# A change to a kernel

A Trainium2 kernel in Tile. Each change is traced through the code before it is run; then its result is given, and at the end why.

## The inputs

From the reference program:

~~~python
D_MODEL = 1024
BATCH = 1
SEQ = 512
DEPTH = 2
GRID_W = 64
CTX_LEN = 256
N_MIXERS = 3
CHUNK = 128
NORM_EPS = 1e-6
RET_HEADS = 4
RET_QK_DIM = 256
RET_V_DIM = 512
RET_QK_WIDTH = RET_HEADS * RET_QK_DIM
RET_WIDTH = RET_HEADS * RET_V_DIM
ROPE_BASE = 10000.0
GM_WIDTH = 2 * D_MODEL
GM_GROUPS = 8
RW_HEAD = 64
RW_WIDTH = D_MODEL
RW_HEADS = RW_WIDTH // RW_HEAD
RW_LORA = 64
RW_LNX_EPS = 64e-5
N_RET = len(range(0, DEPTH, N_MIXERS))
N_GM = len(range(1, DEPTH, N_MIXERS))
N_RW = len(range(2, DEPTH, N_MIXERS))
kernel_name = 'hybrid_retention_gmlp_rwkv7_prefix_dit'
F32 = jnp.float32
~~~

The reference program's inputs, by name, type and shape:

~~~text
x: float32 [1, 512, 1024]
c: float32 [1, 1024]
ctx: float32 [1, 256, 1024]
c_ctx: float32 [1024]
ada_w: float32 [2, 1024, 3072]
ada_b: float32 [2, 3072]
norm_g: float32 [2, 1024]
final_g: float32 [1024]
ret_w_in: float32 [1, 1024, 6144]
ret_decay: float32 [1, 2, 4]
ret_w_out: float32 [1, 2048, 1024]
gm_w_in: float32 [1, 1024, 6144]
gm_vnorm_g: float32 [1, 2048]
gm_w_s: float32 [1, 8, 128, 128]
gm_b_s: float32 [1, 8, 128]
gm_w_out: float32 [1, 2048, 1024]
rw_mu: float32 [0, 6, 1024]
rw_w_rkvg: float32 [0, 4, 1024, 1024]
rw_w0: float32 [0, 2, 1024]
rw_w1: float32 [0, 2, 1024, 64]
rw_w2: float32 [0, 2, 64, 1024]
rw_a0: float32 [0, 2, 1024]
rw_a1: float32 [0, 2, 1024, 64]
rw_a2: float32 [0, 2, 64, 1024]
rw_k_k: float32 [0, 1024]
rw_k_a: float32 [0, 1024]
rw_r_k: float32 [0, 16, 64]
rw_lnx_g: float32 [0, 1024]
rw_lnx_b: float32 [0, 1024]
rw_w_out: float32 [0, 1024, 1024]
~~~

## The kernel

This version passes the check below. Parts that the changes do not touch are left out, as marked.

~~~python
from contextlib import ExitStack
import concourse.bass as bass
import concourse.tile as tile
from concourse import mybir
from concourse._compat import with_exitstack
F32 = mybir.dt.float32
F32R = mybir.dt.float32r
AF = mybir.ActivationFunctionType
ALU = mybir.AluOpType
AX = mybir.AxisListType
P = 128
D = 1024
KT = D // P
SEQ = 512
CTX = 256
HEADS = 4
NT = SEQ // P
NC_T = CTX // P
NK = NT + NC_T
EPS = 1e-6
XW = SEQ + (NT - 1) * P
CW = SEQ + (NC_T - 1) * P
TW = XW + CW
HS = 256
N_WARM = 10
NOSYNC = mybir.DependencyInfo(mybir.DependencyClass.NoSync, mybir.DependencyReason.DATA)
def f32(ap):
    return ap.bitcast(F32)
class Queue:
    def __init__(self, tc, engine):
        self.tc, self.engine, self.kept, self.pinned = tc, engine, False, False
        self.last = self.recent = None
    def fence(self):
        self.last = self.recent
    def __getattr__(self, name):
        op = getattr(self.engine, name)
        def call(*args, **kw):
            made = op(*args, **kw)
            ins = getattr(made, "ins", made)
            before = self.recent if self.pinned else self.last
            if before is not None:
                self.tc.add_manual_dep(ins, before.name, NOSYNC, reason="order of the text")
            self.recent = ins
            if self.kept:
                self.last = ins
            return made
        return call
@with_exitstack
def hybrid_kernel(ctx, tc, xT_d, cT_d, cv_d, sv_d, rows_d, ada0_d, adag_d, w_d, rope_d, dec_d, ws_d, id_d, out_d):
    nc = tc.nc
    pe, act, dve, sp = (Queue(tc, e) for e in (nc.tensor, nc.scalar, nc.vector, nc.sync))
    sb = ctx.enter_context(tc.tile_pool(name="sb", bufs=1))
    ps = ctx.enter_context(tc.tile_pool(name="ps", bufs=8, space=bass.MemoryType.PSUM))
    dram = ctx.enter_context(tc.tile_pool(name="dram", bufs=1, space=bass.MemoryType.DRAM))
    def st(shape, tag, dt=F32, bufs=1, name=None):
        return sb.tile(shape, dt, tag=tag, name=name or tag, bufs=bufs)
    T2 = 11
    HL = 4
    def lay(sizes, bufs=1):
        for tag, n in sizes.items():
            st([P, n // 4], tag, name="lay", bufs=bufs)
    lay({"ones": 512, "sv": 448, "ident": 512, "eps": 4, "cpad": 1024, "root": 4, "lg": 32, "gs0": 64, "sh0": 64,
         "sq0": 16, "sq1": 16, "sq2": 16, "rs0": 1024, "rs1": 1024, "rs2": 1024, "shb": 16, "gate0": 32, "gs1": 32,
         "sh1": 32, "shs": 16, "la": 32, "lb": 32, "lc": 32, "sum0": 16, "sum1": 16, "bns": 768, "mv": 32, "rv": 16})
# ... lines 65 to 68 left out
    lay({"s0": 4096, "s2": 4096, "s3": 4096, "rope": 4096, "w6": 4096, "g2": 4096, "hl0": 8320})
    lay({"t2": 2048}, T2)
    lay({"hl1": 8320, "hl2": 8320, "hl3": 8320})
    lay({"w0": 4096, "w1": 4096, "w2": 4096, "w3": 4096, "w7": 4096, "g0": 4096, "g1": 4096, "dec": 4 * TW})
    hls = [0]
    def hl_tile(moves=False):
        i = hls[0] % HL
        hls[0] += 1
        t = st([P, 2080], f"hl{i}", F32R, name="hl")
        o = 32 if moves != (i % 2 == 1) else 0
        return t[:, o:o + 2048].rearrange("p (a n) -> p a n", a=2)
    def t2(name, shape=(P, 512), dt=F32):
        return st(list(shape), "t2", dt, bufs=T2, name=name)
    def pt(shape=(P, 512), tag="ps"):
        return ps.tile(list(shape), F32, tag=tag, name="pst", bufs=6 if tag == "ps" else 2)
    mm = pe.matmul
    def mm3(out, l, r, first, last):
        (lh, ll), (rh, rl) = l, r
        mm(out, ll, rh, start=first, stop=False, skip_group_check=True)
        mm(out, lh, rl, start=False, stop=False, skip_group_check=True)
        mm(out, lh, rh, start=False, stop=last, skip_group_check=True)
    def split(hl, src, late=None):
        h, l = hl
        act.copy(h, src)
        low = lambda: dve.tensor_tensor(l, src, f32(h), ALU.subtract)
        if late is None:
            low()
        else:
            late.append(low)
    def spill(dst, src):
        nc.gpsimd.dma_start(dst, src)
    def load(dst, src):
        sp.dma_start(dst, src)
    USES = {"B11": ("11",), "B12": ("12",), "T1": ("12", "11"), "T2": ("22", "11"), "B21": ("21",), "T3": ("22", "12"),
            "B22": ("22",), "T4": ("21", "11")}
    AT = {"B11": "11", "B12": "12", "T1": "11", "T2": "11", "B21": "21", "T3": "12", "B22": "22", "T4": "21"}
    WITH = {"B11": "A11", "B21": "A12", "T1": "S1", "T2": "S2", "B22": "S4", "T3": "S3", "T4": "A22"}
    PAIRED = ("B11", "B21", "T1", "T2", "B22", "T3", "T4")
    SINGLE = ("B11", "T1", "T2", "B21", "T3", "B22", "T4")
    class Stream:
        def __init__(self):
            self.items, self.loads, self.raws, self.left, self.tiles = [], [], {}, {}, {}
            self.free, self.stage, self.done, self.sent, self.at = [], 0, 0, 0, -1
            self.gate = self.limit = self.cap = None
            self.summed = set()
        def quad(self, q, names, place=None):
            for name in names:
                self.item(q, name, place)
        def item(self, q, name, place=None):
            self.items.append((q, name, USES[name], AT[name], place))
        def single(self, q, name="plain"):
            self.items.append((q, name, ("w",), "w", None))
        def load(self, key, slots, stage, parts):
            self.loads.append((key, slots, stage, parts))
        def pump_n(self, n):
            self.cap = self.sent + n
            self.pump()
        def pump(self):
            while self.sent < (self.cap or len(self.loads)):
# ... lines 128 to 132 left out
                r = st([P, 1024], ok[0], name="raw")
                for dst, src in parts:
                    load(dst(r), src)
                self.raws[key] = r
                self.left[key] = [ok[0], sum(it[0] == key[0] and key[1] in it[2] for it in self.items)]
# ... lines 138 to 154 left out
        def begin(self):
            q, name, uses, at, place = self.items[self.done]
            self.pump()
            r, hl = self.raws[q, at], hl_tile()
            self.tiles[self.done] = hl
            self.done += 1
            return hl, r, lambda: self.drop(q, uses)
        def sum(self, n):
            if n >= len(self.items) or n in self.summed:
                return
            q, name, uses, at, place = self.items[n]
            if name[0] not in ("T", "gated") or any((q, u) not in self.raws for u in uses):
                return
            self.summed.add(n)
            raw = lambda u: self.raws[q, u]
            r = raw(at)
            if name[0] == "gated":
                g = self.gate[:, name[1]:name[1] + 512].unsqueeze(1).to_broadcast([P, 2, 512])
                rr = r.rearrange("p (e n) -> p e n", e=2)
                dve.tensor_tensor(rr, rr, g, ALU.mult)
            else:
                dve.tensor_tensor(r, raw(uses[0]), raw(uses[1]), ALU.subtract)
        def drop(self, q, uses):
            for u in uses:
                e = self.left[q, u]
                e[1] -= 1
                if not e[1]:
                    self.free.append(e[0])
            self.pump()
        def get(self, ahead=2):
            self.at += 1
            self.upto(self.at + 1 + ahead)
            return self.tiles.pop(self.at)
    Q = Stream()
    W = [f"w{i}" for i in range(7)]
    Q.free += W + ["g0"]
    def narrow_parts(a, b, kh):
        return [(lambda r, s=s: r[:, s * 512:s * 512 + 512], w_d[t][:, kh * 512:kh * 512 + 512]) for s, t in enumerate((a, b))]
    def wide_parts(base, kh, nh):
        return [(lambda r, c=c: r[:, c * 512:c * 512 + 512].rearrange("p (k n) -> p k n", k=2),
                 w_d[base + 2 * kh + c].rearrange("p (k n) -> p k n", k=2)[:, :, nh * HS:nh * HS + HS]) for c in range(2)]
    def parts_of(q, u):
        kind, i = q[0], q[1]
        kh, nh = int(u[0]) - 1, int(u[1]) - 1
        if kind == "kq":
            b = 16 * i + (0 if nh else 2)
            return narrow_parts(b, b + 1, kh)
        if kind == "vz":
            return wide_parts(16 * i + (8 if nh else 4), kh, q[2])
        if kind == "v1":
            return wide_parts(64 + 4 * i, kh, nh)
        return narrow_parts(80 + 2 * i + nh, 96 + 2 * i + nh, kh)
    RAWS = ("11", "12", "22", "21")
    QUADS = (("kq", 0), ("vz", 0, 0), ("vz", 0, 1), ("vz", 1, 0), ("vz", 1, 1), ("kq", 1), ("vz", 2, 0), ("vz", 2, 1),
             ("kq", 2), ("vz", 3, 0), ("kq", 3), ("vz", 3, 1))
    PLAIN = ("B11", "B12", "B21", "B22")
# ... lines 211 to 224 left out
    PROJECTED = len(Q.items)
    def place_at(tag):
        return lambda: st([P, 2, 1024], tag, F32R, name="hl_e")
# ... lines 228 to 237 left out
    def add_out(p, js=range(4)):
        for j in js:
            q = ("o", 4 * p + j)
            h = j // 2 * 512
            Q.single(q, ("gated", h) if p == 3 else "plain")
            Q.load((q, "w"), W, 2, [(lambda r, e=e: r[:, 512 * e:512 * e + 512], w_d[112 + 4 * p + 2 * (j % 2) + e][:, h:h + 512])
                                    for e in range(2)])
    UZ = 8
# ... lines 246 to 253 left out
    A = {}
    def op(key):
        A[key] = st([P, 2, 4, HS], "o" + key, F32R)
    def keep(key, src, ks=(0, 4)):
        k = slice(*ks)
        split((A[key][:, 0, k, :], A[key][:, 1, k, :]), src[:, k, :])
    inside, inside_t = [], []
    def between_modes():
        pr = pt((P, P))
        mm(pr, ones, ones, start=True, stop=True)
    def features(bank, a, w, fresh, ks=range(4)):
        for kt in ks:
            if kt == 3 and inside:
                inside.pop(0)()
            r = (a[:, 0, kt, :], a[:, 1, kt, :])
            for s in range(2):
                o = s * 512 + kt * P
                mm3(bank[:, s * HS:s * HS + HS], (w[:, 0, o:o + P], w[:, 1, o:o + P]), r, fresh and kt == 0 and s == 0, kt == 3)
    def features_first(bank, a, w, fresh, kt):
        rh, rl = a[:, 0, kt, :], a[:, 1, kt, :]
        for m, r in ((0, rh), (1, rh), (0, rl)):
            for s in range(2):
                o = s * 512 + kt * P
                first = fresh and kt == 0 and (m, s) == (0, 0) and r is rh
                mm(bank[:, s * HS:s * HS + HS], w[:, m, o:o + P], r, start=first, stop=kt == 3, skip_group_check=True)
    def tokens(bank, a, w, fresh, ks=range(4)):
        for kt in ks:
            if kt == 1 and inside_t:
                inside_t.pop(0)()
            r = (w[:, 0, kt * HS:kt * HS + HS], w[:, 1, kt * HS:kt * HS + HS])
            for t in range(2):
                l = (a[:, 0, kt, t * P:t * P + P], a[:, 1, kt, t * P:t * P + P])
                mm3(bank[:, t * HS:t * HS + HS], l, r, fresh and kt == 0 and t == 0, kt == 3)
    class Product:
        def __init__(self, product, done, side=None, z="tm"):
            self.product, self.done, self.side, self.z_tag, self.s = product, done, side, z, {}
        def snap(self, key, bank):
            t = self.s[key] = t2("snap")
            act.copy(t, bank)
        def plus(self, key, bank, name):
            t = self.s.pop(key)
            dve.tensor_tensor(t, bank, t, ALU.add)
            self.done(name, t)
        def beside(self, name, w):
            if self.side is None:
                return
            if name == "B11":
                self.c = pt()
                self.product(self.c, self.side[:, :, 0:4, :], w, True)
            else:
                self.product(self.c, self.side[:, :, 4:8, :], w, False)
                self.done("c", self.c)
        def run(self, name, w):
            if name == "B11":
                self.x = pt()
            elif name == "B21":
                self.y = pt(tag="tm")
            elif name == "T1":
                self.z = pt(tag=self.z_tag)
            bank = getattr(self, {"B21": "y", "T1": "z", "B22": "z"}.get(name, "x"))
            self.product(bank, A[WITH[name]], w, name in ("B11", "B21", "T1"))
# ... lines 315 to 328 left out
            if name in ("B11", "B21"):
                self.beside(name, w)
    pe.kept = True
    ones = st([P, P], "ones")
    dve.memset(ones, 1.0)
    sv = st([P, 112], "sv")
    cv = st([P, KT, 2], "cv")
    ident = st([P, P], "ident")
    eps = st([P, 1], "eps")
    dve.memset(eps, EPS)
    xq = {(t, g): st([P, 4, HS], f"s{2 * t + g}", name="xq") for t in range(2) for g in range(2)}
    cq = [st([P, 4, HS], f"g{2 + g}", name="cq") for g in range(2)]
    def load_x(t):
        for g in range(2):
            load(xq[t, g], xT_d[:, 4 * g:4 * g + 4, t * HS:t * HS + HS])
    ada_w = {}
    ADA_AT = ("oS1", "oS2", "oS4", "oA22", "oS1", "oS2", "oS4", ("w7", "g1"))
    def ada0_load(kb):
        at = ADA_AT[kb]
        if type(at) is str:
            whole = st([P, 2, 1024], at, name="ada_w")
            ada_w[kb] = [whole[:, c] for c in range(2)]
        else:
            ada_w[kb] = [st([P, 1024], tag, name="ada_w") for tag in at]
        for c in range(2):
            load(ada_w[kb][c], ada0_d[2 * kb + c])
    nc.scalar.dma_start(cv, cv_d)
    nc.scalar.dma_start(ident, id_d)
    load_x(0)
    load(sv, sv_d)
# ... lines 359 to 364 left out
    for kb in (2, 3):
        ada0_load(kb)
    warm = pt()
    def fill(n):
        for i in range(n):
            mm(warm[:, :P], ones, ones, start=True, stop=True, skip_group_check=True)
    fill(N_WARM)
    adab0 = sv[:, 0:32].rearrange("p (s k r) -> p s k r", s=2, r=2)
# ... lines 373 to 379 left out
    dve.memset(cpad, 0.0)
    act.kept = dve.kept = True
    root = st([P, 1], "root")
    act.activation(root, eps, AF.Silu)
# ... lines 384 to 407 left out
    def half_rows(src, g, t):
        for i in range(2):
            pq = pt()
            for k in range(4):
                pe.transpose(pq[:, k * P:k * P + P], src[:, k, i * P:i * P + P], ident)
            if i == 0:
                act.activation(t2("junk0"), pq, AF.Square, scale=1.0 / 32.0, accum_out=sq[t][:, g, 0:1])
            else:
                dve.bn_stats(bnx[:, t, g, :], pq)
    def inverse(t, then=None):
        s, mv = sq[t], mvx[:, t, :]
        dve.bn_aggr(mv, bnx[:, t, :, :])
        dve.scalar_tensor_tensor(s[:, 1, 1:2], mv[:, 0:1], mv[:, 0:1], mv[:, 1:2], ALU.mult, ALU.add)
        dve.tensor_tensor(s[:, 1, 0:1], s[:, 0, 0:1], s[:, 1, 0:1], ALU.add)
        act.activation(s[:, 1, :], s[:, 1, :], AF.Sqrt, bias=eps, scale=1.0)
        if then:
            then()
        dve.reciprocal(s[:, 1, :], s[:, 1, :])
    def spread(t):
        pr = pt((P, HS), tag="tm")
        for i in range(2):
            mm(pr[:, i * P:i * P + P], sq[t][:, 1, i:i + 1].to_broadcast([P, P]), ident, start=True, stop=True)
        return pr
    def copied(pr, name):
        rs = st([P, HS], name)
        act.copy(rs, pr)
        return rs
    def ada0_mm(kb):
        pa = pt((P, HS), tag="tm")
        rows = ada_w.pop(kb)
        for k in range(KT):
            j = k % 4
            mm(pa[32 * j:32 * j + 32, :], cpad[:, k, :], rows[k // 4][:, j * HS:j * HS + HS], start=(k < 4), stop=(k >= 4))
        e = t2("adae", (P, HS))
        act.copy(e, pa)
        return e
    def ada0_cols(kb, e):
        pq = pt((P, HS), tag="tm")
        for b in range(2):
            pe.transpose(pq[:, b * P:b * P + P], e[:, b * P:b * P + P], ident)
        s = st([P, 2, 2], "ada_s", bufs=2)
        v = pq.rearrange("p (b g r) -> p b r g", b=2, g=4)
        dve.tensor_reduce(s, v[:, :, 0:2, :], axis=AX.X, op=ALU.add)
        dve.tensor_tensor(gs0[:, kb, :], s[:, 0, :], adab0[:, 1, kb, :], ALU.add)
        dve.tensor_tensor(sh0[:, kb, :], s[:, 1, :], adab0[:, 0, kb, :], ALU.add)
        dve.scalar_tensor_tensor(gs0[:, kb, :], gs0[:, kb, :], 1.0, g0[:, kb, :], ALU.add, ALU.mult)
    hc = st([P, 2, KT, HS], "hc", F32R)
    def shifted(f, b, h, l):
        act.activation(h, f, AF.Identity, bias=b, scale=1.0)
        dve.scalar_tensor_tensor(l, f, b, f32(h), ALU.add, ALU.subtract)
    rope = st([P, 2, SEQ], "rope")
    q_d = [[dram.tile([P, 512], F32, name=f"q{h}{t}", tag=f"q{h}{t}") for t in range(2)] for h in range(HEADS)]
    k_d = [[dram.tile([P, 512], F32, name=f"k{h}{t}", tag=f"k{h}{t}") for t in range(2)] for h in range(HEADS)]
    kc_d = [dram.tile([P, 512], F32, name=f"kc{h}", tag=f"kc{h}") for h in range(HEADS)]
    v_d = [[dram.tile([P, 2, 512], F32, name=f"v{h}{t}", tag=f"v{h}{t}") for t in range(2)] for h in range(HEADS)]
    vc_d = [dram.tile([P, 2, 512], F32, name=f"vc{h}", tag=f"vc{h}") for h in range(HEADS)]
    z_d = [[dram.tile([P, 2, 512], F32, name=f"z{h}{t}", tag=f"z{h}{t}") for t in range(2)] for h in range(HEADS)]
    def settled(c):
        t = t2("snap")
        act.copy(t, c)
        return t
    later = []
    def kq_done(h):
        def done(name, c):
            later.append(lambda: kq_finish(h, name, c))
        return done
    def kq_finish(h, name, c):
        if name == "c":
            spill(kc_d[h], c if h == 0 else settled(c))
            return
        th, dst = int(name[0]) - 1, (k_d, q_d)[int(name[1]) - 1]
        sl = slice(th * HS, th * HS + HS)
        two = lambda x: x.rearrange("p (m t) -> p m t", m=2)
        a, b = t2("rope_a"), t2("rope_b")
        for x, w in ((a, 0), (b, 1)):
            dve.tensor_tensor(two(x), two(c), rope[:, w, sl].unsqueeze(1).to_broadcast([P, 2, HS]), ALU.mult)
        dve.tensor_tensor(a[:, 0:HS], a[:, 0:HS], b[:, HS:], ALU.subtract)
        dve.tensor_tensor(a[:, HS:], a[:, HS:], b[:, 0:HS], ALU.add)
        spill(dst[h][th], a)
    def vz_done(h, fh):
        fs = slice(fh * HS, fh * HS + HS)
        def done(name, c):
            if name in ("11", "21", "c"):
                dst = vc_d[h] if name == "c" else v_d[h][int(name[0]) - 1]
                s = c if name == "11" else settled(c)
                spill(dst[:, :, fs], s.rearrange("p (t n) -> p t n", t=2))
                return
            act.activation(c, c, AF.Silu)
            spill(z_d[h][int(name[0]) - 1][:, :, fs], c.rearrange("p (t n) -> p t n", t=2))
        return done
    def project(q):
        if q[0] == "kq":
            return Product(features, kq_done(q[1]), hc)
        return Product(tokens, vz_done(q[1], q[2]), hc)
    f11, f12, f21, f22 = xq[0, 0], xq[0, 1], xq[1, 0], xq[1, 1]
    rs = {}
    NAMES = (("A11", "A12"), ("A21", "A22"))
    AT_S3 = {"A21": "oS3"}
    def come(*what, then=None):
        made = []
        for kb, th in what:
            g, k = divmod(kb, 4)
            r = th // 2
            if r:
                f, h, l = cq[g][:, k, :], hc[:, 0, kb, :], hc[:, 1, kb, :]
            else:
                name = NAMES[th][g]
                if k == 0:
                    A[name] = st([P, 2, 4, HS], AT_S3.get(name, "o" + name), F32R)
                f, h, l = xq[th, g][:, k, :], A[name][:, 0, k, :], A[name][:, 1, k, :]
            dve.scalar_tensor_tensor(f, f, gs0[:, kb, r:r + 1], rs[th], ALU.mult, ALU.mult)
            made.append((f, sh0[:, kb, r:r + 1], h, l))
        if then:
            then()
        for f, b, h, l in made:
            act.activation(h, f, AF.Identity, bias=b, scale=1.0)
        for f, b, h, l in made:
            dve.scalar_tensor_tensor(l, f, b, f32(h), ALU.add, ALU.subtract)
    w0, bank = {}, {}
    def plain(kb, th, nhs=range(2), product=None):
        g = kb // 4
        for nh in nhs:
            if th == 0 and kb % 4 == 0:
                w0[g, nh] = Q.get(ahead=0)
        if th == 2:
            if kb == 0:
                bank["c"] = pt()
            features(bank["c"], hc[:, :, 4 * g:4 * g + 4, :], w0[g, 0], g == 0, (kb % 4,))
            return
        for nh in nhs:
            if kb == 0:
                bank[th, nh] = pt()
            if product:
                product(bank[th, nh], A[NAMES[th][g]], w0[g, nh], g == 0, kb % 4)
            else:
                features(bank[th, nh], A[NAMES[th][g]], w0[g, nh], g == 0, (kb % 4,))
    def cut(tile, k0, k1):
        hl, r, done = tile
        at = lambda x: x.rearrange("p (s k n) -> p s k n", s=2, k=4)[:, :, k0:k1, :]
        h, l = at(hl[:, 0, :]), at(hl[:, 1, :])
        def low():
            dve.tensor_tensor(l, at(r), f32(h), ALU.subtract)
            if k1 == 4:
                done()
        act.copy(h, at(r))
        return low
    half_rows(xq[0, 0], 0, 0)
    fill(2)
    half_rows(xq[0, 1], 1, 0)
    inverse(0)
    es = ada0_mm(0)
    fill(4)
    half_rows(xq[1, 0], 0, 1)
    rs[0] = copied(spread(0), "rs0")
    ada0_cols(0, es)
    w11 = Q.begin()
    def rest_of_x():
        half_rows(xq[1, 1], 1, 1)
        cut(w11, 0, 1)()
    come((0, 0), then=rest_of_x)
    fill(6)
    inverse(1, cut(w11, 1, 2))
    plain(0, 0, (0,), features_first)
    w12 = Q.begin()
    cut(w12, 0, 1)()
    es = ada0_mm(1)
    rs[1] = pr = spread(1)
    come((0, 1), then=lambda: ada0_cols(1, es))
    rs[1] = copied(pr, "rs1")
    plain(0, 0, (1,))
    plain(0, 1, (0,), features_first)
    plain(0, 1, (1,), features_first)
    come((1, 0), (1, 1))
    for w, k0, k1 in ((w12, 1, 2), (w11, 2, 4)):
        cut(w, k0, k1)()
    ada0_load(4)
    Q.pump_n(2)
    for g in range(2):
        load(cq[g], cT_d[:, 4 * g:4 * g + 4, :])
    ada0_load(5)
    plain(1, 0, (0,), features_first)
    es = ada0_mm(2)
    ada0_load(6)
    ada0_load(7)
    load(rope, rope_d)
    plain(1, 1, (0,))
    ada0_cols(2, es)
    come((2, 0), (2, 1))
    cut(w12, 2, 4)()
    plain(1, 0, (1,))
    plain(1, 1, (1,))
    es = ada0_mm(3)
    shb = st([P, 4], "shb")
    plain_done = kq_done(0)
    held = {}
    def hold(*keys):
        for key in keys:
            i = len(held)
            if i % 2 == 0:
                two = st([P, 2, 512], f"g{1 + i // 2}", name="held")
            else:
                two = held[i - 1]
            held[i] = two
            act.copy(two[:, i % 2, :], bank[key])
            plain_done(key if key == "c" else f"{key[0] + 1}{key[1] + 1}", two[:, i % 2, :])
    CTX_COME = {4: (0, 1, 2), 5: (3, 4), 6: (5, 6, 7)}
    CTX_PLAIN = {5: (0, 1, 2), 6: (3, 4), 7: (5, 6, 7)}
    for kb in range(2, 8):
        if kb == 3:
            Q.upto(3)
        plain(kb, 0)
        if kb + 1 < 8:
            ada0_cols(kb + 1, es)
            come((kb + 1, 0), (kb + 1, 1))
        if kb == 3:
            half_rows(cq[0], 0, 2)
        if kb in (3, 7):
            Q.upto({3: 4, 7: 6}[kb])
        plain(kb, 1)
        if kb + 2 < 8:
            es = ada0_mm(kb + 2)
        if kb == 2:
            Q.cap = None
            Q.pump()
        if kb == 3:
            half_rows(cq[1], 1, 2)
            inverse(2)
        if kb == 4:
            rs[2] = copied(spread(2), "rs2")
        come(*((k, 2) for k in CTX_COME.get(kb, ())))
        if kb == 6:
            Q.upto(5)
        if kb == 7:
            hold((0, 0), (0, 1), (1, 0), (1, 1))
            op("S1")
            dve.tensor_tensor(f22, f21, f22, ALU.add)
            dve.tensor_tensor(shb, sh0[:, 0:4, 0], sh0[:, 4:8, 0], ALU.add)
            for k in range(4):
                shifted(f22[:, k, :], shb[:, k:k + 1], A["S1"][:, 0, k, :], A["S1"][:, 1, k, :])
        for k in CTX_PLAIN.get(kb, ()):
            plain(k, 2)
    hold("c")
    Q.limit = PROJECTED
    act.kept = dve.kept = False
    def sum_s2():
        op("S2")
        dve.tensor_tensor(f22, f22, f11, ALU.subtract)
        for k in range(4):
            shifted(f22[:, k, :], sh0[:, 4 + k, 0:1], A["S2"][:, 0, k, :], A["S2"][:, 1, k, :])
    def sum_s4():
        op("S4")
        dve.tensor_tensor(f12, f12, f22, ALU.subtract)
        keep("S4", f12)
    def sum_s3():
        op("S3")
        dve.tensor_tensor(f11, f11, f21, ALU.subtract)
        keep("S3", f11)
    spot = [0]
    def bg_raw(tags):
        spot[0] += 1
        return st([P, 1024], tags[spot[0] % len(tags)], name="bg")
    def ada_piece(i, tag, tags):
        a = st([P, D], tag, name="ada_a")
        rows = []
        for k in range(KT + 1):
            if k < KT:
                rows.append(bg_raw(tags))
                load(rows[k], adag_d[8 * i + k])
            if k == 0:
                yield None
                continue
            r, c = rows[k - 1], cpad[:, k - 1, 0:1]
            if k == 1:
                dve.tensor_scalar(a, r, c, None, ALU.mult)
            else:
                dve.scalar_tensor_tensor(a, r, c, a, ALU.mult, ALU.add)
            yield None
        yield a
    def columns(a, dst):
        pr = pt(tag="tm")
        for j in range(2):
            mm(pr[32 * j:32 * j + 32, :], ones[:, 0:32], a[:, j * 512:j * 512 + 512], start=True, stop=True)
        e = t2("cole")
        act.copy(e[0:64, :], pr[0:64, :])
        yield
        pq = pt((P, 4, 64), tag="tm")
        for b in range(4):
            pe.transpose(pq[:, b, :], e[0:64, b * P:b * P + P], ident[0:64, 0:64])
        v = pq.rearrange("p b (j r) -> p r j b", r=32)
        dve.tensor_copy(dst.rearrange("p (j b) -> p j b", j=2), v[:, 0, :, :])
    gate0 = st([P, KT], "gate0")
    gs1 = st([P, KT], "gs1")
    sh1 = st([P, KT], "sh1")
    shs = st([P, 4], "shs")
    def background():
        for i in range(4):
            a = None
            for a in ada_piece(i, *(("g1", ("g2", "g3")) if i < 3 else ("oA22", ("w2", "w3")))):
                if a is None:
                    yield
            yield
            if i == 0:
                yield from columns(a, gate0)
                dve.tensor_tensor(gate0, gate0, gateb0, ALU.add)
            elif i == 1:
                yield from columns(a, sh1)
                dve.tensor_tensor(sh1, sh1, adab1[:, 0, :], ALU.add)
                dve.tensor_tensor(shs, sh1[:, 0:4], sh1[:, 4:8], ALU.add)
            elif i == 2:
                yield from columns(a, gs1)
                dve.tensor_tensor(gs1, gs1, adab1[:, 1, :], ALU.add)
                dve.scalar_tensor_tensor(gs1, gs1, 1.0, g1, ALU.add, ALU.mult)
            else:
                gb = st([P, D], "g1", name="gateb1")
                load(gb, rows_d[0:1, :].partition_broadcast(P))
                yield
                yield
                yield
                for j in range(2):
                    pr = pt(tag="tm")
                    mm(pr, ones, a[:, j * 512:j * 512 + 512], start=True, stop=True)
                    dve.tensor_tensor(gb[:, j * 512:j * 512 + 512], pr, gb[:, j * 512:j * 512 + 512], ALU.add)
                Q.gate = gb
            yield i
    bg = background()
    def aside(work):
        act.pinned = dve.pinned = True
        r = next(work, None)
        act.pinned = dve.pinned = False
        return r
    def step():
        return aside(bg)
    dts = {}
    def decay(h, tags=("w1", "g0")):
        dt = dts[h] = st([P, TW], "dec", name="dt")
        es = []
        for i in range(3):
            for j in range(len(es), min(i + 2, 3)):
                es.append(bg_raw(tags))
                load(es[j], dec_d[2 * j])
            e = es[i]
            act.activation(e[:, 0:512], e[:, 0:512], AF.Exp, scale=lg[:, h:h + 1])
            act.activation(e[:, 512:], e[:, 512:], AF.Exp, scale=lg[:, 4 + h:5 + h])
            n = min(512, max(0, XW - 512 * i))
            o = 512 * i
            if n:
                dve.tensor_tensor(dt[:, o:o + n], e[:, 0:n], e[:, 512:512 + n], ALU.mult)
            if n < 512:
                dve.tensor_tensor(dt[:, o + n:o + 512], e[:, n:512], e[:, 512 + n:], ALU.add)
            if i == 0:
                z = P * (NT - 1)
                dve.tensor_tensor(dt[:, z:z + P], dt[:, z:z + P], ident, ALU.add)
            yield
    qk = {}
    def halves(t):
        h, l = t[:, 0], t[:, 1]
        act.copy(h, f32(l))
        dve.tensor_tensor(l, f32(l), f32(h), ALU.subtract)
    def load_qk(h):
        tags = ("s0", "s1", "s2", "s3", "w4") if h % 2 == 0 else ("rope", "w5", "w6", "g2", "g3")
        srcs = (k_d[h][0], q_d[h][0], k_d[h][1], kc_d[h], q_d[h][1])
        t = []
        for tag, src in zip(tags, srcs):
            t.append(st([P, 2, 2, HS], tag, F32R, name="qk"))
            load(f32(t[-1][:, 1]).rearrange("p a b -> p (a b)"), src)
            if len(t) % 2:
                yield
        for x in t:
            halves(x)
            yield
        qk[h] = (t[1], t[4]), (t[0], t[2]), t[3]
        yield
    wos = {}
    def load_wo(h):
        raws = []
        for c in range(4):
            for j in range(len(raws), min(c + 2, 4)):
                raws.append(st([P, 1024], ("w0", "w7")[j % 2], name="raw"))
                load(raws[j], w_d[16 * h + 12 + j])
            if c == 0:
                yield
            w = hl_tile()
            split((w[:, 0, :], w[:, 1, :]), raws[c])
            wos.setdefault(h, []).append(w)
            yield
    vv = {}
    def load_v(h):
        v = []
        for tag, src in zip(("oA11", "oS1", "oS2"), (*v_d[h], vc_d[h])):
            v.append(st([P, 2, 2, 512], tag, F32R, name="v"))
            load(f32(v[-1][:, 1]), src)
            yield
        z = st([P, NT, 512], "oA12", name="z")
        for t in range(2):
            load(z[:, 2 * t:2 * t + 2, :], z_d[h][t])
        yield
        for x in v:
            halves(x)
            yield
        vv[h] = v, z
        yield
    def popped():
        if later:
            later.pop(0)()
    def drained(gen):
        for _ in gen:
            pass
    two = {q: project(q) for q in pair}
    sums = {("B11", 1): sum_s2, ("T1", 0): sum_s4, ("T2", 0): sum_s3, ("B22", 0): decay_logs}
    inside_t.append(between_modes)
    for name in PAIRED:
        for i, q in enumerate(pair):
            two[q].run(name, Q.get())
            sums.get((name, i), lambda: None)()
        if name not in ("B11", "T1"):
            popped()
    Q.free.remove("g0")
    dec0 = decay(0, ("g0", "s3"))
    pieces = []
    qk0 = load_qk(0)
    v0 = load_v(0)
    for n, q in enumerate(QUADS[3:]):
        pr = project(q)
        if n == 0:
            inside_t.append(between_modes)
        for i, name in enumerate(SINGLE):
            pr.run(name, Q.get())
            if i % 2:
                popped()
            if 2 not in pieces and i not in (2, 4):
                pieces.append(step())
            if n == 5 and i % 2 == 0:
                aside(dec0)
            if n >= 6:
                aside(qk0)
            if n == 8:
                aside(v0)
    while later:
        popped()
    drained(dec0)
    drained(qk0)
    drained(v0)
    acc = st([P, KT, SEQ], "hc", name="acc")
    def attend(h, qs, vs):
        q, k, kc = qk.pop(h)
        v, z = vv.pop(h)
        dt = dts[h]
        og = [st([P, 2, 4, HS], tag, F32R, name="og") for tag in ("oS3", "oS4")]
        steps = [(hf, j) for hf in range(2) for j in range(0, NK, 2)]
        ph, po, pend, due = {}, {}, [], []
        def key(j):
            return (k[j // 2], j % 2) if j < NT else (kc, j - NT)
        def score(hf, j):
            p = pt(tag="tm")
            for o in range(2):
                src, jj = key(j + 1 - o)
                for m in range(2):
                    l = (src[:, 0, m, jj * P:jj * P + P], src[:, 1, m, jj * P:jj * P + P])
                    mm3(p[:, o * HS:o * HS + HS], l, (q[hf][:, 0, m, :], q[hf][:, 1, m, :]), m == 0, m == 1)
            j1 = j + 1
            s0 = hf * HS - P * j1 + P * (NT - 1) if j < NT else XW + hf * HS - P * (j1 - NT) + P * (NC_T - 1)
            base = dt[:, s0:s0 + HS]
            both = bass.AP(base.tensor, base.offset, [base.ap[0], (P, 2), (1, HS)])
            two = lambda x: x.rearrange("p (o t) -> p o t", o=2)
            a = t2("pf")
            dve.scalar_tensor_tensor(two(a), two(p), 1.0 / 16.0, both, ALU.mult, ALU.mult)
            if due:
                dve.fence()
            hl = t2("ph", dt=F32R), t2("pl", dt=F32R)
            split(hl, a)
            ph[hf, j] = hl
        def pv(hf, j):
            if j == 0:
                po[hf] = [pt(), pt()]
            h, l = ph.pop((hf, j))
            src = v[j // 2]
            for jj in range(2):
                for t in range(2):
                    o = (1 - jj) * HS + t * P
                    mm3(po[hf][t], (h[:, o:o + P], l[:, o:o + P]), (src[:, 0, jj, :], src[:, 1, jj, :]),
                        j + jj == 0, j + jj == NK - 1)
            if j == NK - 2:
                finish(hf)
        def finish(hf):
            ss = st([P, 2], "ss", bufs=2)
            for t in range(2):
                act.activation(t2("junk"), po[hf][t], AF.Square, accum_out=ss[:, t:t + 1])
            act.activation(ss, ss, AF.Sqrt, bias=eps, scale=1.0 / 512)
            due.append(lambda: gated(hf, ss))
            if hf == 1:
                due.pop(0)()
        def gated(hf, ss):
            dve.reciprocal(ss, ss)
            gts = []
            for t in range(2):
                g = t2("gt")
                dve.scalar_tensor_tensor(g, po[hf][t], ss[:, t:t + 1], z[:, 2 * hf + t, :], ALU.mult, ALU.mult)
                gts.append(g)
            pend.append((hf, gts))
        def flip():
            hf, gts = pend.pop(0)
            for fp in range(2):
                pq = pt()
                for b in range(2):
                    for t in range(2):
                        o = b * HS + t * P
                        pe.transpose(pq[:, o:o + P], gts[t][:, (2 * fp + b) * P:(2 * fp + b) * P + P], ident)
                src = pq.rearrange("p (b t) -> p b t", b=2)
                split((og[hf][:, 0, 2 * fp:2 * fp + 2, :], og[hf][:, 1, 2 * fp:2 * fp + 2, :]), src)
        LAG = 2
        wo = load_wo(h)
        for i in range(len(steps) + LAG):
            if i < len(steps):
                score(*steps[i])
            if due:
                due.pop(0)()
                aside(qs)
                aside(wo)
            if i >= LAG:
                pv(*steps[i - LAG])
            if due:
# ... lines 929 to 934 left out
            if (h, i) == (0, 2):
                sp.pinned = True
                for c in range(4):
                    load(acc[:, 2 * c:2 * c + 2, :], xT_d[:, 2 * c:2 * c + 2, :])
# ... lines 939 to 944 left out
    def project_out(ws, og, flip, parts, then=None, between=None, prepare=None):
        for hf in range(2):
            sl = slice(hf * HS, hf * HS + HS)
            for c in range(4):
# ... lines 949 to 957 left out
                for mi in range(2):
                    m = 2 * c + mi
                    if between and mi == (hf == 1 and c < 2):
                        between(hf, c)
                    p = pt((P, HS))
                    for kk in range(4):
                        o = kk * 256 + mi * P
# ... lines 965 to 978 left out
    vt_d = [dram.tile([P, NT, HS], F32, name=f"vt{i}", tag=f"vt{i}") for i in range(8)]
    x1_d = [dram.tile([P, 512], F32, name=f"x1{i}", tag=f"x1{i}") for i in range(8)]
    flipped = []
    sums = [st([P, 2, 2], f"sum{hf}", name="sums") for hf in range(2)]
    quarter = {q: st([P, 4, HS], f"s{i}", name="f" + q) for i, q in enumerate(("11", "12", "21", "22"))}
    def half_sum(hf, m):
        if hf == 1:
            sl = slice(hf * HS, hf * HS + HS)
            v = quarter["22"][:, m % 4, :]
            if m < 4:
                act.activation(v, acc[:, m, sl], AF.Copy, scale=gs1[:, m:m + 1])
            else:
                dve.scalar_tensor_tensor(v, acc[:, m, sl], gs1[:, m:m + 1], v, ALU.mult, ALU.add)
    def by_tokens(hf, g):
        for i in range(2):
            t = 2 * hf + i
            pq = pt()
            for k in range(4):
                pe.transpose(pq[:, k * P:k * P + P], acc[:, 4 * g + k, t * P:t * P + P], ident)
            act.activation(t2("junk0"), pq, AF.Square, accum_out=sums[hf][:, g, i:i + 1])
            flipped.append((2 * t + g, pq))
    def residual():
        while flipped:
            i, pq = flipped.pop(0)
            xs = t2("xs")
            act.copy(xs, pq)
            spill(x1_d[i], xs)
    def inverse(hf):
        s = sums[hf]
        dve.tensor_scalar(s[:, 0, :], s[:, 0, :], 1.0 / D, EPS, ALU.mult, ALU.add)
        for i in range(2):
            act.activation(s[:, 1, i:i + 1], s[:, 1, i:i + 1], AF.Sqrt, bias=s[:, 0, i:i + 1], scale=1.0 / D)
        dve.reciprocal(s[:, 1, :], s[:, 1, :])
    def rms(hf):
        pr = pt((P, HS), tag="tm")
        for i in range(2):
            mm(pr[:, i * P:i * P + P], sums[hf][:, 1, i:i + 1].to_broadcast([P, P]), ident, start=True, stop=True)
        rs = st([P, HS], "rs1", name="rs1")
        act.copy(rs, pr)
        act.fence()
        return rs.unsqueeze(1).to_broadcast([P, 4, HS])
    def scaled(f, hf, g, rb):
        dve.tensor_tensor(f, acc[:, 4 * g:4 * g + 4, hf * HS:hf * HS + HS], rb, ALU.mult)
        for k in range(4):
            kk = 4 * g + k
            act.activation(f[:, k, :], f[:, k, :], AF.Identity, bias=sh1[:, kk:kk + 1], scale=gs1[:, kk:kk + 1])
# ... lines 1025 to 1074 left out
    def prepare():
        Q.stage = 2
        Q.free += V1_SLOTS[len(W):] + [w for w in W if w not in Q.free]
        Q.pump()
        Q.upto(FIRST_V1 + 4)
    def turned(hf, c):
        first_half(hf, c)
        if hf == 1 and c >= 2:
            Q.upto(FIRST_V1 + 3 + c)
    project_out(wos.pop(HEADS - 1), og, flip, (), then=half_sum, between=turned, prepare=prepare)
    bns = st([P, NT, 8, 6], "bns")
    def v1_done(cb):
        def done(name, c):
            if name == "21":
                t = t2("snap")
                act.copy(t, c)
                c = t
            th, nh = int(name[0]) - 1, int(name[1]) - 1
            stats.append((th, 2 * cb + nh, c))
            spill(vt_d[2 * cb + nh][:, 2 * th:2 * th + 2, :], c.rearrange("p (t n) -> p t n", t=2))
        return done
    stats = []
    def statistics(n):
        while len(stats) > n:
            th, cb, c = stats.pop(0)
            for t in range(2):
                dve.bn_stats(bns[:, 2 * th + t, cb, :], c[:, t * HS:t * HS + HS])
# ... lines 1102 to 1139 left out
    def yf(f):
        return ys[f % 6] if f < 14 else late_y[f - 14]
    def out1(p, hfs=range(2)):
        for hf in hfs:
            ws = [Q.get() for _ in range(2)]
            settle()
            for t in range(NT):
                last = (p, hf, t) == (3, 1, NT - 1)
                for c in range(2 if last else 1):
                    n = HS if last else 512
                    pr = pt((P, n))
                    for k in range(4):
                        y = yf(4 * p + k)
                        w = ws[k // 2][:, :, k % 2 * 512 + c * n:k % 2 * 512 + c * n + n]
                        mm3(pr, (y[:, 0, t * P:t * P + P], y[:, 1, t * P:t * P + P]), (w[:, 0, :], w[:, 1, :]), k == 0, k == 3)
                    if last:
                        last_part(t, c, pr)
                    else:
                        drain(p, t, hf, pr)
    def drain(p, t, hf, pr):
        h = slice(hf * 512, hf * 512 + 512)
        s = o1[t][:, h]
        if p == 0:
            act.copy(s, pr)
            return
        dve.tensor_tensor(s, pr, s, ALU.add)
        if p == 2:
            dve.tensor_tensor(s, s, Q.gate[:, h], ALU.mult)
            nc.gpsimd.dma_start(s, x1_d[2 * t + hf], accum_op=ALU.add)
        if p == 3:
            final(t, hf, s, h)
    ends = {}
    def final(t, hf, s, h):
        if hf == 0:
            ends[t] = (st([P, 2], "fss", bufs=4), st([P, D], f"w{t}", name="o"))
        ss, o = ends[t]
        act.activation(t2("junk1"), s, AF.Square, accum_out=ss[:, hf:hf + 1])
        if hf == 0:
            dve.tensor_scalar(ss[:, 0:1], ss[:, 0:1], 1.0 / D, EPS, ALU.mult, ALU.add)
# ... lines 1179 to 1187 left out
        load(rows[:, 512:], o[:, 512:])
    def last_part(t, c, pr):
        ss, o = ends[t]
        h = slice(512 + c * HS, 512 + c * HS + HS)
        s = o1[t][:, h]
        dve.tensor_tensor(s, pr, s, ALU.add)
        act.activation(t2("junk1")[:, 0:HS], s, AF.Square, accum_out=ss[:, 1:2])
        if c == 0:
            dve.scalar_tensor_tensor(ss[:, 0:1], ss[:, 1:2], 1.0 / D, ss[:, 0:1], ALU.mult, ALU.add)
# ... lines 1197 to 1208 left out
    def load_vt(i):
        v = vts[i] = st([P, NT, HS], "w7", name="vt")
        load(v, vt_d[i])
    def norm_vt(i):
        for n in range(NT):
            v = vts[i][:, n, :]
            act.activation(v, v, AF.Identity, bias=nm[:, n:n + 1], scale=rv[:, n:n + 1])
    def gate_f(f, pm, mine):
        g = f // 2
        a = t2("ya")
        z1 = t2("yz")
        bb = bsb[:, g * P:g * P + P].unsqueeze(1).to_broadcast([P, NT, P])
        for th in range(2):
            act.activation(z1[:, th * HS:th * HS + HS], mine[th][:, HS:], AF.Silu)
# ... lines 1223 to 1232 left out
    def settle():
        while behind:
            behind.pop(0)()
    def spatial(i, s, pms):
        pm = pms[s] = pt()
        for n in range(NT):
            mm(pm[:, n * P:n * P + P], vts[i][:, n, s * P:s * P + P], wsT[:, i * P:i * P + P], start=True, stop=True)
    for i in range(UZ):
        got, pms = {}, {}
# ... lines 1242 to 1270 left out
    def tiles(w):
        return np.ascontiguousarray(w)
# ... lines 1273 to 1277 left out
    two = lambda v: np.repeat(col(v), 2, axis=1)
# ... lines 1279 to 1295 left out
    def cols(w, n):
        k, m = w.shape
        return w.reshape(k // P, P, m // n, n).transpose(2, 1, 0, 3)
    def narrow(w):
        return cols(w, P).reshape(-1, P, 1024)
    def wide(w):
        t = w.reshape(4, 2, P, 512).transpose(0, 2, 1, 3)
        return t.reshape(4, P, 1024)
# ... lines 1304 to 1320 left out
def _constants():
# ... lines 1322 to 1332 left out
    e2 = np.concatenate([np.maximum(-d, 0), SEQ - sc + p], axis=1)
    m1 = np.concatenate([d >= 0, np.ones((P, CW), bool)], axis=1)
    m2 = np.concatenate([d <= 0, np.ones((P, CW), bool)], axis=1)
    dec = np.zeros((2 * (TW // 512), P, 1024), f)
    for i in range(TW // 512):
# ... lines 1338 to 1341 left out
_ORDER = ["xT", "cT", "cv", "sv", "rows", "ada0", "adag", "w", "rope", "dec", "ws", "id"]
def kernel(**inputs):
# ... lines 1344 to 1352 left out
    for name in _ORDER:
        a = laid[name]
        arrays[f"in_{name}_dram"] = a
        args.append(nc.dram_tensor(f"in_{name}_dram", a.shape, _mybir.dt.from_np(a.dtype), kind="ExternalInput").ap())
    out = nc.dram_tensor("out_0_dram", (SEQ, D), _mybir.dt.float32, kind="ExternalOutput").ap()
# ... lines 1358 to 1362 left out
~~~

## The check

Each version is built for the chip and then run in the instruction-level simulator with its race detector on. The run must end, and the outputs must be finite and agree with the reference within bounds. A version can fail by a data race, a semaphore race, a deadlock, NaN or inf, wrong values, a read of memory that it has not written, or a refusal by the build. The simulator fills memory that was never written with NaN and refuses most reads of bytes that still belong to an earlier tile. Tile gives a tile its slot at its first write; tiles of one tag take their slots in the order in which the code first writes them, while other ready work may be reordered; a deadlock over slots is found when the kernel is built.

## Change 1, to the kernel above

~~~diff
--- before.py
+++ after.py
@@ -683,18 +683,21 @@
                 dve.scalar_tensor_tensor(a, r, c, a, ALU.mult, ALU.add)
             yield None
         yield a
+    def summed(a):
+        pr = pt((P, HS), tag="tm")
+        for j in range(4):
+            mm(pr[32 * j:32 * j + 32, :], ones[:, 0:32], a[:, j * HS:j * HS + HS], start=True, stop=True)
+        e = t2("cole", (P, HS))
+        act.copy(e, pr)
+        return e
     def columns(a, dst):
-        pr = pt(tag="tm")
-        for j in range(2):
-            mm(pr[32 * j:32 * j + 32, :], ones[:, 0:32], a[:, j * 512:j * 512 + 512], start=True, stop=True)
-        e = t2("cole")
-        act.copy(e[0:64, :], pr[0:64, :])
+        e = summed(a)
         yield
-        pq = pt((P, 4, 64), tag="tm")
-        for b in range(4):
-            pe.transpose(pq[:, b, :], e[0:64, b * P:b * P + P], ident[0:64, 0:64])
+        pq = pt((P, 2, P), tag="tm")
+        for b in range(2):
+            pe.transpose(pq[:, b, :], e[:, b * P:b * P + P], ident)
         v = pq.rearrange("p b (j r) -> p r j b", r=32)
-        dve.tensor_copy(dst.rearrange("p (j b) -> p j b", j=2), v[:, 0, :, :])
+        dve.tensor_copy(dst.rearrange("p (j b) -> p j b", j=4), v[:, 0, :, :])
     gate0 = st([P, KT], "gate0")
     gs1 = st([P, KT], "gs1")
     sh1 = st([P, KT], "sh1")
@@ -722,10 +725,13 @@
                 load(gb, rows_d[0:1, :].partition_broadcast(P))
                 yield
                 yield
+                e = summed(a)
                 yield
                 for j in range(2):
                     pr = pt(tag="tm")
-                    mm(pr, ones, a[:, j * 512:j * 512 + 512], start=True, stop=True)
+                    for i in range(2):
+                        r = 64 * j + 32 * i
+                        mm(pr[:, i * HS:i * HS + HS], ident[:, r:r + 1].to_broadcast([P, P]), e, start=True, stop=True)
                     dve.tensor_tensor(gb[:, j * 512:j * 512 + 512], pr, gb[:, j * 512:j * 512 + 512], ALU.add)
                 Q.gate = gb
             yield i
~~~

### Trace

1. The hunks.
- Hunk 1 adds `summed(a)`: PSUM tile `pr` (128, 256) of tag "tm", four matmuls into quadrants j = 0..3, and a copy into a "t2" tile `e` (128, 256). `columns` calls it; `pq` becomes (128, 2, 128), with two full transposes, and `dst` is split with j=4.
- Hunk 2, branch i == 3 of `background`: adds `e = summed(a)` before the third `yield`. Each full-bank matmul becomes two of 256 columns, with a broadcast column of `ident` as the stationary operand and `e` as the moving one.

2. Shapes in `summed`. `a` is [128, 1024]. For j = 0 the output is partitions 0:32 from `a[:, 0:256]`; j = 2 gives 64:96 from 512:768; j = 3 gives 96:128 from 768:1024. The stationary `ones[:, 0:32]` has K = 128, M = 32. So `e[p, n]` is the sum over partitions of `a[:, 256*(p//32) + n]`. Is an output starting at partition 96 legal? The Trainium skill, "TensorE: Matmul & The Clock Gate", lists 0/32/64/96 as column tile positions, set by the output's start partition. All four matmuls start their inputs at partition 0, so they are column tiles of one row tile, each on its own quadrant. Each has `start=True, stop=True` and nothing accumulates. All 128 × 256 elements are written before `act.copy(e, pr)` reads them, so `e` has no unwritten byte.

3. Indices in `columns`. `pq[p, b, q] = e[q, 128b + p]` = S[256*(q//32) + 128b + p], S being the column sums. The view `"p b (j r) -> p r j b", r=32` splits 128 into j = 4, r = 32; `v[:, 0]` has shape (128, 4, 2) and holds S[256j + 128b + p]. `dst` has 8 columns, index 2j + b, and 128*(2j + b) = 256j + 128b. First: j=0, b=0 is column 0, S[p]. Middle: j=1, b=1 is column 3, S[384 + p]. Last: j=3, b=1 is column 7, S[896 + p]. The old code gave column 4j + b = S[512j + 128b + p], that is S[128k + p] for column k as well. The two mappings agree.

4. Transposes. Input `e[:, 0:128]` and `e[:, 128:256]` with the whole `ident`, fp32, outputs at bytes 0..511 and 512..1023 of one bank. The second start clears bits of the bank, not data, and no later matmul adds there. The VectorE copy reads one PSUM input and follows both writes through the tile dependency on `pq`. Space is one bank as before.

5. The broadcast in hunk 2. The stationary operand is L[k, m] = ident[k, r] for every m, so out[m, n] = e[r, n].
- j=0, i=0: r = 0, S[0:256], into `pr[:, 0:256]`.
- j=0, i=1: r = 32, S[256:512], into `pr[:, 256:512]`.
- j=1, i=0: r = 64, S[512:768]; j=1, i=1: r = 96, S[768:1024].
These are added to `gb[:, j*512:j*512+512]`, the columns the old `mm(pr, ones, a[...])` produced. The other 127 rows of `e` are multiplied by zero; could one be NaN and poison the sum? Step 2 shows every row of `e` written with a finite sum, so the products are plain zeros.

6. Two start matmuls in one bank. The Trainium skill, "PSUM — Partial Sum Buffer", says the start flag clears the written-bits over the bank and the quadrants written, and leaves the data. The hazard it warns of needs a later non-start matmul into the first group's columns. Here i = 0 has `stop=True` and is never added to, so its 256 columns survive for the read by `dve.tensor_tensor`.

7. Operand legality. `ident[:, r:r+1].to_broadcast([P, P])` keeps dim 0 over 128 partitions, starts at byte 4r (aligned for fp32), and has a free step of 0. The Trainium skill does not say whether a zero step is allowed in the stationary operand. The printed `spread` and `rms` build and run this very operand, an fp32 [P, 1] column broadcast to [P, P] as first argument with start and stop into a slice of a "tm" tile; only the source tile and N (256 against 128, limit 512) differ. `ident` is written by `nc.scalar.dma_start(ident, id_d)` and its tag is laid with one slot of its own, so its bytes stand for the whole kernel.

8. PSUM slots of tag "tm" (bufs=2). Does the change hold a slot longer? In `columns` the count is unchanged: `pr` is released by the copy in the same step. Branch i == 3 gains one tile, written by four matmuls and read by `act.copy` with no `yield` between. `Product.run` keeps at most `y` and `z` in "tm". The lines of `run` and of `attend` that release or step around them are left out. By the printed lines, `step()` in the projection loop ends once 2 is in `pieces`, and that path has the same tile sequence as before. The new tile sits one step ahead of the two existing "tm" tiles; the other printed users in that phase, `score` tiles, are read right after their matmuls by `scalar_tensor_tensor`. A cycle is not visible in the printed lines.

9. SBUF slots of tag "t2" (bufs=11). In `columns`, `e` lives across one `yield` as before and shrinks from 2048 to 1024 bytes. In branch i == 3 a new `e` lives across one `yield`. With `LAG = 2`, `attend` holds up to three pairs `ph`/`pl` (6), one `pf`, two `gt` and a short-lived `junk`: about 10, and 11 with `e`. This is tight, but `pf` is freed by the `split` directly after it and `junk` by the activation that writes it, so waiting for a slot likely stalls rather than locks. Where `bg` is stepped after the projection loop is not printed, so the true overlap cannot be counted.

10. Neighbours and moved reads. The new `act.copy` is pinned behind the previous ScalarE instruction by `aside`; it needs only the four matmuls, which need `a`, finished by `scalar_tensor_tensor` steps earlier in the text. The read of `a` (tag "oA22") moves one step earlier, still after `yield a`, and frees that slot sooner. The removed matmuls carried no wait that others used: the add into `gb` still depends on `load(gb, ...)` and on `pr`. No DMA or DRAM access is changed.

11. Weighing. Indices, coverage and accumulation flags trace to the same values as before, up to fp32 rounding of a multiplication by one. No fault is certain. The remaining possibilities, in order: a slot cycle on "t2" or "tm" from the extra `summed` in branch i == 3, which depends on unprinted lines, then a builder check on the new matmuls. The riskiest new access is the broadcast matmul reading all 128 rows of `e`; it is closed by the four-quadrant loop and `act.copy(e, pr)` in `summed`. The forecast is that the version passes.

Verdict before the run: it passes the check (chance of passing: 85 in 100).

### Result

The version passed the check.

## Why change 1 passed

A near version failed with a data race:

~~~text
PsumBankConflict: PSUM bank conflict (core 0): PE WRITE(pst_5567) and the earlier PE WRITE(pst_5567) both use PSUM bank 6, partitions 0-31, and nothing orders them: the earlier instruction is PE instruction #3623 and engine PE is only synchronized with PE instructions through #3586. PSUM collision: two Tensor Engine matmuls from different row tiles (stationary operands at SBUF partitions 0 and 32, tiling mode 32x128) write the same PSUM bank quadrant (partitions 0-127 and 0-127) without ordering. The PE array runs different row tiles of one tiling mode concurrently; on trn2 this is NRT error 1004 (PSUM_COLLISION) at 4 or more fp32 columns per matmul and silently wrong sums at 1-2 columns.
[cut]
~~~

From that version to this one:

~~~diff
--- before.py
+++ after.py
@@ -732,5 +732,5 @@
                     for i in range(2):
                         r = 64 * j + 32 * i
-                        mm(pr[:, i * HS:i * HS + HS], ones[r:r + 1, :], e[r:r + 1, :], start=i == 0, stop=True, skip_group_check=True)
+                        mm(pr[:, i * HS:i * HS + HS], ident[:, r:r + 1].to_broadcast([P, P]), e, start=True, stop=True)
                     dve.tensor_tensor(gb[:, j * 512:j * 512 + 512], pr, gb[:, j * 512:j * 512 + 512], ALU.add)
                 Q.gate = gb
~~~

The most fragile place is the pair of matmuls that fill the two halves of one `pt(tag="tm")` bank in branch i == 3. Each must broadcast row r of `e`, with r = 0, 32 for j = 0 and r = 64, 96 for j = 1.

The near version selected the row by slicing, `ones[r:r + 1, :], e[r:r + 1, :]`. The start partition of the operands is the row tile position, so for j = 0 the two matmuls sat in different row tiles. The message describes this: stationary operands at SBUF partitions 0 and 32, tiling mode 32x128, both writing partitions 0-127 of PSUM bank 6, unordered. The pair is likely i = 0 and i = 1 of j = 0. The rule comes from the message and from the Trainium skill, "PSUM — Partial Sum Buffer": different row tiles must not write one bank at the same time, and software must order them. The two agree.

This version selects the row with `ident[:, r:r + 1].to_broadcast([P, P])` and the whole `e`. Both operands start at partition 0 and span 128 partitions, so both matmuls use one row tile and queue order suffices. The price is reading all 128 rows of `e`, which the `range(4)` loop of `summed` fills. On the chip: not run.

The trace in hindsight. Steps 2, 3 and 5 decided the values. The trace asked the row-tile question only in step 2, for `summed`; for the broadcast pair, step 7 noted the operand "keeps dim 0 over 128 partitions" but never drew the consequence, and step 6 tested only the written-bits. Step 11 named the right matmul as riskiest, for a different hazard (unwritten rows). Steps 8 and 9 rested on left-out lines, and step 7 on the likeness to `spread` and `rms`. The result settles those doubts for this build: no slot cycle on "t2" or "tm", no refusal of the zero-step operand or the output at partition 96.

To carry over. When a change makes two matmuls write the same PSUM bank and quadrant, compare the start partitions of their SBUF operands: slices starting at 0 and 32 are different row tiles and, in one tiling mode, collide unless ordered, while operands spanning all 128 partitions from partition 0 share one row tile.
